# A change to a kernel

A Trainium2 kernel in raw Bass for eight cores. Each change is traced through the code before it is run; then its result is given, and at the end why.

## The inputs

From the reference program:

~~~python
D_MODEL = 1024
BATCH = 1
SEQ = 16384
DEPTH = 1
DEC_BATCH = 2
DEC_SEQ = 8192
PAST_LEN = 128
N_GROUPS = 3
WINDOWS = (128, 512, 2048)
DILATIONS = (1, 4, 16)
HEADS_PER_GROUP = 8
HEAD_DIM = 64
ATTN_WIDTH = HEADS_PER_GROUP * HEAD_DIM
QKV_WIDTH = N_GROUPS * ATTN_WIDTH
CONV_WIDTH = 512
CONV_K = 3
N_BRANCH = 2
IN_WIDTH = 3 * QKV_WIDTH + ATTN_WIDTH + 4 * CONV_WIDTH + N_BRANCH * D_MODEL
RMS_EPS = 1e-6
NEG_BIG = -1e30
kernel_name = "hybrid_dilated_attn_shortconv_encoder"
def setup_inputs(seed: int = 0) -> dict:
    key = jax.random.key(seed)
    ks = jax.random.split(key, 10)
    f32 = jnp.float32
    x_prompt = jax.random.normal(ks[0], (BATCH, SEQ, D_MODEL), f32)
    x_sample = jax.random.normal(ks[1], (DEC_BATCH, DEC_SEQ, D_MODEL), f32)
    norm_g = 1.0 + 0.02 * jax.random.normal(ks[2], (DEPTH, D_MODEL), f32)
    w_in = jax.random.normal(ks[3], (DEPTH, D_MODEL, IN_WIDTH), f32) * D_MODEL ** -0.5
    b_gate = 0.01 * jax.random.normal(ks[4], (DEPTH, N_BRANCH * D_MODEL), f32)
    conv_w = jax.random.normal(ks[5], (DEPTH, CONV_K, CONV_WIDTH), f32) * CONV_K ** -0.5
    w_attn_out = jax.random.normal(ks[6], (DEPTH, ATTN_WIDTH, D_MODEL), f32) * ATTN_WIDTH ** -0.5
    w_conv_out = jax.random.normal(ks[7], (DEPTH, CONV_WIDTH, D_MODEL), f32) * CONV_WIDTH ** -0.5
    w_o = jax.random.normal(ks[8], (DEPTH, D_MODEL, D_MODEL), f32) * D_MODEL ** -0.5
    final_g = 1.0 + 0.02 * jax.random.normal(ks[9], (D_MODEL,), f32)
    return {"x_prompt": x_prompt, "x_sample": x_sample, "norm_g": norm_g, "w_in": w_in,
            "b_gate": b_gate, "conv_w": conv_w, "w_attn_out": w_attn_out,
            "w_conv_out": w_conv_out, "w_o": w_o, "final_g": final_g}
~~~

## The kernel

This version passes the check below. Parts that the changes do not touch are left out, as marked.

~~~python
import contextlib
import heapq
import numpy as np
import ml_dtypes
import concourse.bass as bass
import concourse.mybir as mybir
from concourse.bass_utils import run_bass_kernel_spmd
F32 = mybir.dt.float32
BF16 = mybir.dt.bfloat16
AF = mybir.ActivationFunctionType
ALU = mybir.AluOpType
NCORES = 8
D = 1024
INW = 9216
TOK_CORE = 4096
NHALF = 2
NOWN = 2048
WIN = 4096
HST = 4352
XROWS = 6144
EPS = 1e-6
DIL = (1, 4, 16)
VB_T = 192
C_Q, C_K, C_V, C_ZA, C_HC, C_GB, C_GC, C_ZB, C_G = 0, 1536, 3072, 4608, 5120, 5632, 6144, 6656, 7168
CF_HB, CF_CW, CF_FL, CF_BG, CF_MH = 0, 16, 28, 32, 48
def _slopes():
    n = 24
    s = 2.0 ** (-8.0 * np.arange(1, n + 1) / n)
    return s.astype(np.float32).reshape(3, 8)
def _etab():
    sl = _slopes()
    out = np.zeros((24, 128, 256), np.float32)
# ... lines 33 to 43 left out
def _patterns():
    p = np.zeros((128, 6, 64), np.float32)
    for g in range(3):
        lower = np.arange(128) < 64
        p[:, g, :] = lower[:, None]
        p[:, 3 + g, :] = (~lower)[:, None]
    return p.astype(ml_dtypes.bfloat16).reshape(128, 6 * 64)
class Ref:
    __slots__ = ("a", "cells", "n")
    def __init__(self, a, cells, n):
        self.a = a
        self.cells = cells
        self.n = n
class Buf:
    def __init__(self, space, cell, byte0, ap2d, isz):
        self.space, self.cell, self.byte0, self.isz = space, cell, byte0, isz
        self.t, self.off, self.ps = ap2d.tensor, ap2d.offset, ap2d.ap[0][0]
        self.w = ap2d.ap[1][1]
        self.memo = {}
    def ap(self, col, dims, p0=0, npart=128):
        key = (col, tuple(map(tuple, dims)), p0, npart)
        if key not in self.memo:
            starts = np.array([col])
            for st, n in dims[:-1]:
                starts = (starts[:, None] + st * np.arange(n)[None, :]).ravel()
            st, n = dims[-1]
            if st == 1:
                lo = (self.byte0 + starts * self.isz) // self.cell
                hi = (self.byte0 + (starts + n) * self.isz - 1) // self.cell
                cells = {c for a, b in zip(lo.tolist(), hi.tolist()) for c in range(a, b + 1)}
            else:
                starts = (starts[:, None] + st * np.arange(n)[None, :]).ravel()
                cells = set(((self.byte0 + starts * self.isz) // self.cell).tolist())
            a = bass.AP(self.t, self.off + p0 * self.ps + col, [[self.ps, npart]] + [list(d) for d in dims])
            self.memo[key] = Ref(a, frozenset((self.space, c) for c in cells), int(np.prod([d[1] for d in dims])))
        return self.memo[key]
    def cols(self, c0, n, p0=0, npart=128):
        return self.ap(c0, [[1, n]], p0, npart)
# ... lines 82 to 84 left out
LAT = {"pe": 0.25, "act": 0.12, "dve": 0.12, "pool": 0.18}
class Recorder:
    def __init__(self):
        self.ops = []
        self.lastw = {}
        self.readers = {}
        self.tag = ""
    def add(self, engs, fns, cost, reads, writes, dma=None):
        o = Op()
        o.i, o.fns, o.cost, o.dma = len(self.ops), fns, cost, dma
        o.engs = engs if isinstance(engs, tuple) else (engs,)
        o.tag = self.tag
        deps = set()
        rc = set().union(*[r.cells for r in reads]) if reads else set()
        wc = set().union(*[w.cells for w in writes]) if writes else set()
        lastw, readers = self.lastw, self.readers
        for c in rc:
            w = lastw.get(c)
            if w is not None:
                deps.add(w)
            if c[0] == "ps":
                deps.update(readers.get(c, ()))
        for c in wc:
            w = lastw.get(c)
            if w is not None:
                deps.add(w)
            deps.update(readers.get(c, ()))
        for c in rc:
            readers.setdefault(c, []).append(o.i)
        for c in wc:
            lastw[c] = o.i
            readers[c] = []
        o.deps = deps
        self.ops.append(o)
        return o
    def schedule(self, window):
# ... lines 121 to 133 left out
        dma_free = {"sp": 0.0, "pool": 0.0}
        order = []
        def offer(o):
            for n in o.engs:
                cand[n].append(o)
        for o in ops:
            if o.nd == 0:
                offer(o)
        while len(order) < len(ops):
# ... lines 143 to 145 left out
            for n in names:
# ... lines 147 to 153 left out
                if t0 is None:
                    continue
                pick = min((o for o in cand[n] if o.i <= lim and o.ready <= t0), key=lambda o: o.i)
                if best is None or (t0, pick.i) < best[:2]:
                    best = (t0, pick.i, n, pick)
            t0, _, n, o = best
            for m in o.engs:
                cand[m].remove(o)
            o.eng = n
            cost = o.cost[o.engs.index(n)] if isinstance(o.cost, tuple) else o.cost
            o.start = t0
            free[n] = t0 + cost
            if o.dma is not None:
                begin = max(t0 + cost, dma_free[n])
                both = max(0.0, dma_free["pool" if n == "sp" else "sp"] - begin) / 2
                dma_free[n] = begin + o.dma[1] + min(both, o.dma[1])
                o.end = dma_free[n] + 2.0
            else:
                o.end = t0 + cost
            done[o.i] = True
            order.append(o)
            for s in o.succ:
                q = ops[s]
                lat = 0.0 if o.dma is not None else LAT[n] if (q.engs != (n,) or n == "pe") else 0.06
                if n == "pe" and q.engs == ("pe",):
                    lat = 0.0
                q.ready = max(q.ready, o.end + lat)
                q.nd -= 1
                if q.nd == 0:
                    offer(q)
        return order
    def assign(self, order, n_sp, n_pool):
        ops = self.ops
        count = dict.fromkeys(("pe", "act", "dve", "pool"), 0)
        dcount = {}
        ring = {"sp": 0, "pool": 0}
        size = {"sp": n_sp, "pool": n_pool}
        known = {n: {} for n in ("pe", "act", "dve", "pool", "sp")}
        clock = {}
        last = {}
        for o in order:
            k = known[o.eng]
            need = []
            deps = [ops[d] for d in o.deps]
            if o.dma is not None:
                name = "d_%s%d" % (o.eng, ring[o.eng] % size[o.eng])
                ring[o.eng] += 1
                if name in last:
                    deps.append(last[name])
                last[name] = o
                dcount[name] = dcount.get(name, 0) + 16
# ... lines 205 to 220 left out
            for s, v in need:
                best[s] = max(best.get(s, 0), v)
            o.waits = list(best.items())[::-1]
            c = dict(k)
            c[o.token[0]] = o.token[1]
            clock[o.i] = c
        return count, dcount
def build_program():
    nc = bass.Bass("TRN2", target_bir_lowering=False)
    R = Recorder()
    xw = nc.dram_tensor("xw", [XROWS, D], F32, kind="ExternalInput")
    wblk = nc.dram_tensor("wblk", [88 * 128, 1024], F32, kind="ExternalInput")
    gvec = nc.dram_tensor("gvec", [D], F32, kind="ExternalInput")
    fgvec = nc.dram_tensor("fgvec", [D], F32, kind="ExternalInput")
    cfp_d = nc.dram_tensor("cfp", [128, 32], F32, kind="ExternalInput")
    cbf_d = nc.dram_tensor("cbf", [128, 512], BF16, kind="ExternalInput")
    et_d = nc.dram_tensor("etab", [4 * 128, 1536], BF16, kind="ExternalInput")
    y_d = nc.dram_tensor("y", [TOK_CORE, D], F32, kind="ExternalOutput")
    ck_d = nc.dram_tensor("ck", [12 * 128, 2048], BF16)
    cv_d = nc.dram_tensor("cv", [12 * 128, 16 * VB_T], BF16)
    NSP, NPOOL = 48, 24
    with contextlib.ExitStack() as es:
        def sb(name, shape, dt):
            return es.enter_context(nc.sbuf_tensor(name, shape, dt))
        YB = 115 * 1024
        hnT_t = sb("hnT", [128, 8 * HST], BF16)
# ... lines 247 to 253 left out
        ps_t = es.enter_context(nc.psum_tensor("ps", [128, 4096], F32))
        sem = {n: es.enter_context(nc.semaphore("s_" + n)) for n in ("pe", "act", "dve", "pool", "rt")}
        for i in range(NSP):
            sem["d_sp%d" % i] = es.enter_context(nc.semaphore("d_sp%d" % i))
        for i in range(NPOOL):
            sem["d_pool%d" % i] = es.enter_context(nc.semaphore("d_pool%d" % i))
        hnT = Buf("hnT", 128, 0, hnT_t[:], 2)
# ... lines 261 to 267 left out
        def yb(kb, nbytes, dt):
            lo = int(kb * 1024)
            assert lo % 32 == 0 and lo + nbytes <= YB, (kb, nbytes)
            a = Y_t[:, lo // 2:(lo + nbytes) // 2]
            if dt == F32:
                a = a.bitcast(F32)
            return Buf("Y", 128, lo, a, 4 if dt == F32 else 2)
        bankv = [Buf("ps", 2048, 2048 * b, ps_t[:, 512 * b:512 * (b + 1)], 4) for b in range(8)]
        bankb = [Buf("ps", 2048, 2048 * b, ps_t[:, 512 * b:512 * (b + 1)].bitcast(BF16), 2) for b in range(8)]
        bank2 = [Buf("ps", 2048, 2048 * b, ps_t[:, 512 * b:512 * (b + 2)], 4) for b in range(7)]
# ... lines 278 to 283 left out
        accV = yb(80, 16384, F32)
        prV = [yb(96 + 4 * i, 4096, BF16) for i in range(2)]
        rscV = [yb(104 + 2 * i, 2048, F32) for i in range(2)]
        thV = [yb(108 + 2 * i, 2048, F32) for i in range(2)]
        thL = thV + [yb(28, 2048, F32), yb(30, 2048, F32)]
        uV = yb(32, 8320, F32)
        gzV = yb(40.25, 8192, F32)
        hcsV = [yb(48.25 + 2 * i, 2048, F32) for i in range(2)]
        thbV = [yb(112, 2048, F32), yb(52.5, 2048, F32)]
        caV = yb(56, 8192, F32)
        conv_buf = [(uV, gzV, hcsV, thbV, caV),
                    (yb(56, 8320, F32), yb(64.5, 8192, F32), [yb(72.5 + 2 * i, 2048, F32) for i in range(2)],
                     [yb(76.5, 2048, F32), yb(112, 2048, F32)], yb(104, 8192, F32))]
        mergedV = yb(32, 32768, BF16)
        tgaV = [yb(64 + 4 * i, 2048, F32) for i in range(2)]
        tgcV = [yb(66 + 4 * i, 2048, F32) for i in range(2)]
        woV = yb(72, 16384, BF16)
        gb0 = yb(0, 4096, F32)
        land = [yb(k, 4096, F32) for k in (4, 8, 12, 20, 84, 88, 92, 96, 100)]
        landc = {"i": 0}
        xt0 = land[:4]
        xn0 = [yb(k, 2048, BF16) for k in (24, 26, 30)]
        jk0 = yb(28, 2048, BF16)
        gb1 = yb(88, 4096, F32)
        xt1 = [yb(92 + 4 * i, 4096, F32) for i in range(3)]
        xn1 = [yb(108 + 2 * i, 2048, BF16) for i in range(2)]
        jk1 = yb(112, 2048, BF16)
        fgV = yb(16, 4096, F32)
        jk3 = yb(20, 2048, BF16)
        xt3 = [yb(104, 4096, F32)] + [yb(4 * i, 4096, F32) for i in range(4)]
        def c_act(n):
            return 0.17 + n * 0.00084
        def c_dve(n):
            return 0.15 + n * 0.00105
        def c_dve2(n):
            return 0.15 + n * 0.00053
        def act(out, in_, func, scale=1.0, bias=None, accum=None):
            kw = {}
            rd, wr = [in_], [out]
            if bias is not None:
                kw["bias"] = bias.a
                rd.append(bias)
            if accum is not None:
                kw["accum_out"] = accum.a
                wr.append(accum)
            R.add("act", [lambda e: e.activation(out=out.a, in_=in_.a, func=func, scale=scale, **kw)],
                  c_act(in_.n) + (0.2 if accum is not None else 0), rd, wr)
        def tt(out, a, b, op, fast=False, eng="dve"):
            R.add(eng, [lambda e: e.tensor_tensor(out=out.a, in0=a.a, in1=b.a, op=op)],
                  c_dve2(out.n) if fast else c_dve(out.n), [a, b], [out])
        def stt(out, a, scalar, b, op0, op1, eng="dve"):
            rd = [a, b]
            sc = scalar
            if isinstance(scalar, Ref):
                rd.append(scalar)
                sc = scalar.a
            R.add(eng, [lambda e: e.scalar_tensor_tensor(out=out.a, in0=a.a, scalar=sc, in1=b.a, op0=op0, op1=op1)],
                  c_dve(out.n), rd, [out])
        def ts(eng, out, a, s1, s2, op0, op1=None, cost=None):
            rd = [a]
            sc1 = s1
            if isinstance(s1, Ref):
                rd.append(s1)
                sc1 = s1.a
            kw = {"op1": op1} if op1 is not None else {}
            R.add(eng, [lambda e: e.tensor_scalar(out=out.a, in0=a.a, scalar1=sc1, scalar2=s2, op0=op0, **kw)],
                  cost if cost is not None else c_dve(out.n), rd, [out])
        def copy(out, in_, engs=("act", "dve"), dcost=None):
            if isinstance(engs, str):
                engs = (engs,)
            costs = tuple(c_act(in_.n) if n == "act" else (dcost or c_dve(in_.n)) for n in engs)
            o = R.add(engs, None, costs, [in_], [out])
            def fn(e):
                if o.eng == "act":
                    return e.activation(out=out.a, in_=in_.a, func=AF.Copy)
                return e.tensor_copy(out=out.a, in_=in_.a)
            o.fns = [fn]
        def mm_cost(n, k):
            return 0.062 if k == 16 else max(n, 64) / 2400.0 + 0.0023
        def pe(mms, writes):
            rd = {}
            for m in mms:
                rd[id(m[1])] = m[1]
                rd[id(m[2])] = m[2]
            fns = [(lambda e, m=m: e.matmul(m[0].a, lhsT=m[1].a, rhs=m[2].a, start=m[3], stop=m[4])) for m in mms]
            R.add("pe", fns, sum(mm_cost(m[2].n, m[5]) for m in mms), list(rd.values()), writes)
        fence = {"n": 0}
        def tiled(mms, banks, give=None, take=None):
            rd = {}
            for m in mms:
                rd[id(m[1])] = m[1]
                rd[id(m[2])] = m[2]
            fns = [(lambda e, m=m: e.matmul(m[0].a, lhsT=m[1].a, rhs=m[2].a, start=m[3], stop=m[4],
                                            skip_group_check=True)) for m in mms]
            if give is not None:
                def giving(e, fn=fns[give]):
                    fence["n"] += 1
                    return fn(e).then_inc(sem["rt"], 1)
                def taking(e, fn=fns[take]):
                    return fn(e)._wait_ge(sem["rt"], fence["n"])
                fns[give], fns[take] = giving, taking
            R.add("pe", fns, 0.19 + sum(0.0275 if m[2].n == 128 else 0.017 for m in mms), list(rd.values()),
                  [bankv[b].cols(0, 512) for b in banks])
        def transposes(pairs, writes):
            rd = {id(i): i for _, i in pairs}
            fns = [(lambda e, o=o, i=i: e.transpose(out=o.a, in_=i.a, identity=ident.a)) for o, i in pairs]
            R.add("pe", fns, 0.0575 * len(pairs), list(rd.values()) + [ident], writes)
        def dma(q, out, in_, reads, writes, us):
            R.add(q, [lambda e: e.dma_start(out=out, in_=in_)], 0.45 if q == "sp" else 0.6, reads, writes, ("d", us))
        def dram_ref(name, i):
            return Ref(None, frozenset([(name, i)]), 0)
        def own0(h):
            return 1024 + 2048 * h
        def hc(t):
            return t if t < WIN else t - WIN
        def own_rhs(h, kt, c):
            return hnT.cols(kt * HST + hc(own0(h) + 512 * c), 512)
        UNITS = ([(hp, g) for hp in range(4) for g in range(3)],) * 2
        FIRST_CONV = (1, 0)
        def unit_group(h, u):
            return 24 * h + u + (h == 0 and u > 0)
        def conv_group(h, ct):
            return 1 if (h, ct) == (0, 0) else 24 * h + 12 + ct
        seq = [None] * 48
        for h in range(NHALF):
            for u, (hp, g) in enumerate(UNITS[h]):
                grp = [c + g * 512 + hp * 128 for c in (C_Q, C_K, C_V)]
                if u % 3 == 1 and hp > 0:
                    grp.append(C_ZA + (hp - 1) * 128)
                if u == 11:
                    grp.append(C_ZA + 3 * 128)
                seq[unit_group(h, u)] = grp
            for ct in range(4):
# ... lines 417 to 420 left out
        PLACE = {2: (1, 0, 3)}
        def wload(k, js=range(4), after=()):
            if k >= len(seq):
                return
            assert k == wst["i"] - (js[0] > 0)
            wst["i"] = k + 1
            for j, col in enumerate(seq[k]):
                if j not in js:
                    continue
                s = wslot(k, j)
                src = bass.AP(wblk, (col // 128) * 128 * 1024, [[1024, 128], [1, 1024]])
                o = wbf.cols(s * 1024, 1024)
                dma("pool", o.a, src, list(after), [o], 1.7)
        def next_land():
            landc["i"] += 1
            return land[(landc["i"] - 1) % len(land)]
        def wblock(k, j):
            col, s = seq[k][j], wslot(k, j)
            f = next_land().cols(0, 1024)
            dma("sp", f.a, bass.AP(wblk, (col // 128) * 128 * 1024, [[1024, 128], [1, 1024]]), [], [f], 1.9)
            copy(wbf.cols(s * 1024, 1024), f, ("dve", "act"), dcost=0.65)
        def wslot(k, j):
            assert wst["i"] > k
            return 4 * (k % 2) + PLACE.get(k, range(4))[j]
        def w_lhsT(s, kt):
            return wbf.cols(s * 1024 + kt * 128, 128)
        ring = {"r": tuple(range(8)), "i": 0, "at": dict.fromkeys(range(8), 0)}
        def use_bank(b):
            ring["i"] += 1
            ring["at"][b] = ring["i"]
            return b
        def next_bank(among=None):
            return use_bank(min(among or ring["r"], key=lambda b: (ring["at"][b], b)))
        def proj(bk, s, parts):
            mms = []
            for rhs, out in parts:
                for kt in range(8):
                    mms.append((out, w_lhsT(s, kt), rhs(kt), kt == 0, kt == 7, 128))
            pe(mms, [bankv[bk].cols(0, 512)])
        def proj_own(bk, s, h, c, by_block=False):
            if by_block:
                for j in range(4):
                    proj(bk, s, [(lambda kt: hnT.cols(kt * HST + hc(own0(h) + 512 * c) + 128 * j, 128),
                                  bankv[bk].cols(128 * j, 128))])
                return
            proj(bk, s, [(lambda kt: own_rhs(h, kt, c), bankv[bk].cols(0, 512))])
        R_stat = {"i": 0}
        def rms_stat(src, junk):
            c0 = 2 * (R_stat["i"] % 16)
            R_stat["i"] += 1
            ms, rs = stat.cols(c0, 1), stat.cols(c0 + 1, 1)
            act(junk, src, AF.Square, scale=1.0 / 32, accum=ms)
            mh = cf.cols(CF_MH, 1)
            ts("pool", ms, ms, EPS, None, ALU.add, cost=0.25)
            R.add("pool", [lambda e: e.tensor_tensor(out=rs.a, in0=ms.a, in1=mh.a, op=ALU.pow)], 0.65, [ms, mh], [rs])
            return rs
        lnc = {"i": 0}
        def ln_tok(t, xts, xns, gb, junk, bank):
            i = lnc["i"]
            lnc["i"] += 1
            xt, xn = xts[i % len(xts)], xns[i % len(xns)]
            o = xt.cols(0, 1024)
            dma("sp", o.a, bass.AP(xw, t * D, [[D, 128], [1, D]]), [], [o], 1.9)
            rs = rms_stat(o, junk.cols(0, 1024))
            stt(xn.cols(0, 1024), o, rs, gb.cols(0, 1024), ALU.mult, ALU.mult)
            pb = bankb[bank]
            transposes([(pb.cols(kt * 128, 128), xn.cols(kt * 128, 128)) for kt in range(8)], [pb.cols(0, 1024)])
            for col in [hc(t)] + ([t] if WIN <= t < HST else []):
                copy(hnT.ap(col, [[HST, 8], [1, 128]]), pb.ap(0, [[128, 8], [1, 128]]), dcost=0.69)
        def load_vec(v, buf):
            o = buf.cols(0, 1024)
            dma("sp", o.a, bass.AP(v, 0, [[0, 128], [1, D]]), [], [o], 1.7)
        def ln_own(p, bank):
            ln_tok(1024 + 128 * p, [next_land()], xn0, gb0, jk0, bank)
        def ln_halo(t, bank):
            ln_tok(t, xt0, xn0, gb0, jk0, bank)
        def ln_h1(i, bank):
            ln_tok(4096 + 128 * i, xt1, xn1, gb1, jk1, bank)
        NFIRST = (1, 4, 16)
        def tile_dims(g, first, isz):
            if g == 0:
                return 0 if first else 16, [[isz, 1]]
            if g == 1:
                return 0 if first else 4, [[5 * isz, 4]]
            return 0 if first else 16, [[isz, 16]]
        def carry(h, g, hp, par):
            n, row = NFIRST[g], hp * 3 + g
            kd = bass.AP(ck_d, row * 128 * 2048, [[2048, 128], [1, 128 * n]])
            vd = bass.AP(cv_d, row * 128 * 16 * VB_T, [[16 * VB_T, 128], [VB_T, n], [1, VB_T]])
            rk, rv = dram_ref("ck", row), dram_ref("cv", row)
            t0, vdims = tile_dims(g, h == 1, VB_T)
            k, v = ktV[par].cols(0 if h else 2048, 128 * n), vbV[par].ap(t0 * VB_T, vdims + [[1, VB_T]])
            if h == 0:
                dma("sp", kd, k.a, [k], [rk], 0.15 * n)
                dma("sp", vd, v.a, [v], [rv], 0.2 * n)
            else:
                dma("sp", k.a, kd, [rk], [k], 0.15 * n)
                dma("sp", v.a, vd, [rv], [v], 0.2 * n)
        def pieces(h, g, hp, par, k, by_block=()):
            sq, sk, sv = wslot(k, 0), wslot(k, 1), wslot(k, 2)
            by_chunk = [[], [], [], []]
            rest = []
            o0 = own0(h)
            kt_b, vb_b = ktV[par], vbV[par]
            def setup():
                nf = NFIRST[g]
                ones = {0: [[VB_T // 2, 17 - h]], 1: [[5 * VB_T // 2, 4], [VB_T // 2, 5 - h]],
                        2: [[VB_T // 2, 32 - 16 * h]]}[g]
                t0 = {0: h, 1: h, 2: 16 * h}[g]
                o = vbF[par].ap(t0 * VB_T // 2 + 32, ones + [[1, 32]])
                R.add("pool", [lambda e: e.memset(o.a, 1.0019378662109375)], 0.3 + 0.001 * o.n, [], [o])
                m0, mdims = tile_dims(g, h == 0, VB_T)
                copy(vb_b.ap(m0 * VB_T + 64, mdims + [[1, 64]]), patt.ap((g if h == 0 else 3 + g) * 64, [[0, nf], [1, 64]]),
                     "dve", dcost=0.2 + 0.00027 * 64 * nf)
                if h == 1:
                    carry(1, g, hp, par)
            def span(t, n):
                return lambda kt: hnT.cols(kt * HST + hc(t), n)
            def keys(t, col):
                def f():
                    bk = next_bank()
                    b = bankv[bk].cols(0, 512)
                    proj(bk, sk, [(span(t, 512), b)])
                    copy(kt_b.cols(col, 512), b)
                return f
            def query(c, cb=False):
                def f():
                    bk = next_bank()
                    proj_own(bk, sq, h, c, cb)
                    if g == 0:
                        dst, src = qtV[par].cols(512 * c, 512), bankv[bk].cols(0, 512)
                    elif g == 1:
                        dst = qtV[par].ap(128 * c, [[512, 4], [1, 128]])
                        src = bankv[bk].ap(0, [[1, 4], [4, 128]])
                    else:
                        dst = qtV[par].ap(32 * c, [[128, 16], [1, 32]])
                        src = bankv[bk].ap(0, [[1, 16], [16, 32]])
                    copy(dst, src)
                return f
            def vals(tiles, t0, st, cb=False):
                def f():
                    bk = next_bank()
                    bv = bankv[bk]
                    n = len(tiles)
                    mms = [(bv.cols(j * 128, 128), hnT.ap(kt * HST + hc(t), [[step_, 128]]), w_lhsT(sv, kt),
                            kt == 0, kt == 7, step_) for j, (t, step_) in enumerate(tiles) for kt in range(8)]
                    for i in range(0, 8 * n, 8 if cb else 8 * n):
                        pe(mms[i:i + (8 if cb else 8 * n)], [bv.cols(0, 512)])
                    copy(vb_b.ap(t0 * VB_T, [[VB_T * st, n], [128, 2], [1, 64]]),
                         bv.ap(0, [[128, n], [64, 2], [1, 64]]))
                return f
            if g == 2:
                b0 = o0 - 1024
                for x in ((0, 1) if h == 0 else (1,)):
                    for c in range(4):
                        by_chunk[0].append(keys(b0 + 2048 * x + 512 * c, 2048 * x + 512 * c))
                        by_chunk[2].append(vals([(b0 + 2048 * x + 4 * c + j, 16) for j in range(4)], 16 * x + 4 * c, 1))
                by_chunk[1] += [query(c) for c in range(4)]
            elif g == 1:
                b0 = o0 - 256
                for n in range(h, 5):
                    by_chunk[0].append(keys(b0 + 512 * n, 512 * n))
                    by_chunk[2].append(vals([(b0 + 512 * n + j, 4) for j in range(4)], n, 5))
                by_chunk[1] += [query(c) for c in range(4)]
            else:
                b0 = o0 - 64
                def tiles0(ns):
                    return [(b0 + 128 * n, 1) for n in ns]
                def edge0():
                    bk = next_bank()
                    b = bankv[bk].cols(0, 128)
                    proj(bk, sk, [(lambda kt: hnT.ap(kt * HST + b0, [[2112, 2], [1, 64]]), b)])
                    copy(kt_b.ap(0, [[2112, 2], [1, 64]]), bankv[bk].ap(0, [[64, 2], [1, 64]]))
                def own_keys(c):
                    def f():
                        bk = next_bank()
                        proj_own(bk, sk, h, c, c in by_block)
                        copy(kt_b.cols(64 + 512 * c, 512), bankv[bk].cols(0, 512))
                    return f
                for c in range(4):
                    if h == 0:
                        by_chunk[c] += [own_keys(c), query(c, c in by_block)]
                        ns = range(max(4 * c, 1), 4 * c + 4)
                    else:
                        by_chunk[c] += [keys(b0 + 128 + 512 * c, 128 + 512 * c), query(c)]
                        ns = range(4 * c + 1, 4 * c + 5)
                    by_chunk[c].append(vals(tiles0(ns), ns[0], 1, c in by_block))
                if h == 0:
                    rest += [edge0, vals(tiles0((0, 16)), 0, 16)]
            def keep():
                if h == 0:
                    carry(0, g, hp, par)
            rest.append(keep)
            return setup, by_chunk, rest
        def flat(h, u, k):
            hp, g = UNITS[h][u]
            s, bc, rest = pieces(h, g, hp, u % 2, k)
            return [s] + [p for c in bc for p in c] + rest
        prc = {"i": 0}
        def group(g, par, es_, c, first):
            def tiles(x):
                if g == 0:
                    n = 4 * c + x
                    return n, n, n + 1
                if g == 1:
                    return 4 * c + x, 5 * c + x, 5 * c + x + 1
                return 4 * c + x, 4 * c + x, 16 + 4 * c + x
            def ktile(c, x, t, hh):
                if g == 0:
                    col, st = 128 * (4 * c + x + t), 1
                elif g == 1:
                    col, st = 512 * (x + t) + c, 4
                else:
                    col, st = 2048 * t + 4 * c + x, 16
                return ktV[par].ap(col, [[st, 128]], 64 * hh, 64)
# ... lines 636 to 648 left out
            def probs():
                for hh in range(2):
                    p = pr.cols(hh * 1024, 1024)
                    act(p, bank2[2 + 2 * hh].cols(0, 1024), AF.Exp, scale=0.125)
                    p4 = pr.ap(hh * 1024, [[256, 4], [1, 256]])
                    tt(p4, p4, etv.ap(es_ * 1536 + (g * 2 + hh) * 256, [[0, 4], [1, 256]]), ALU.mult, fast=True)
            def values(phase):
                mms = []
                for wide in (True, False):
                    for x in range(4):
                        _, lo, hi = tiles(x)
                        for rt in range(2):
                            hh = rt ^ phase
                            t = (1 - rt) if wide else rt
                            c0 = 0 if wide else 64 * rt
                            n = 128 if wide else 64
                            first = wide and x == 0 and phase == 0
                            mms.append((bankv[pv[hh]].cols(x * 128 + c0, n),
                                        vbV[par].cols((lo, hi)[t] * VB_T + 64 * hh, 128, 64 * rt, 64),
                                        pr.cols(hh * 1024 + x * 256 + t * 128 + c0, n, 64 * rt, 64),
                                        first, phase == 1 and not wide and x == 3, 64))
                return mms
# ... lines 671 to 686 left out
        def step(grp):
            prev, pend[0] = pend[0], grp
            sc = (grp or prev)[0]()
            if prev is not None:
                prev[4].extend(next_bank((0, 1, 6, 7)) for _ in range(2))
            if prev is None:
                tiled(sc, (2, 3, 4, 5))
            else:
                va, vb = prev[2](0), prev[2](1)
                tiled(va + sc + vb, (2, 3, 4, 5) + tuple(prev[4]), len(va) - 1, len(va) + len(sc))
                prev[3]()
            if grp is not None:
                grp[1]()
        finc = {"i": 0}
        def fin_gate(h, sza, cc, th):
            bk = next_bank()
            bv = bankv[bk].cols(0, 512)
            proj_own(bk, sza, h, cc)
            act(th, bv, AF.Tanh, scale=0.5)
            stt(th, th, 1.0, bv, ALU.add, ALU.mult)
# ... lines 707 to 719 left out
        def fin_both(h, hp, sza, cc):
            th = thV[cc % 2].cols(0, 512)
            fin_gate(h, sza, cc, th)
            fin_rest(hp, cc, th)
        def load_et(i, after=()):
            o = etv.cols((i % 2) * 1536, 1536)
            dma("sp", o.a, bass.AP(et_d, (i % 4) * 128 * 1536, [[1536, 128], [1, 1536]]), list(after), [o], 1.25)
        def masks(h):
            if h == 0:
                ts("dve", patt.cols(0, 192), cbf.cols(0, 192), cf.cols(CF_FL, 1), 1.0, ALU.mult, ALU.add)
            else:
                ts("dve", patt.cols(192, 192), cbf.cols(192, 192), cf.cols(CF_FL + 3, 1), 1.0, ALU.mult, ALU.add)
        def attention(h, more=()):
            fin = []
            for u in range(12):
                hp, g = UNITS[h][u]
                gi = u % 3
                R.tag = "att%d.%d" % (h, u)
                if gi == 1:
                    if h * 4 + hp + 1 < 8:
                        load_et(h * 4 + hp + 1)
                k2 = unit_group(h, u + 2)
                if u < 11:
                    wload(k2)
                    nxt = flat(h, u + 1, unit_group(h, u + 1))
                else:
                    nxt = [lambda cc=cc: conv_chunk(h, FIRST_CONV[h], cc) for cc in range(4)]
                per = (len(nxt) + 3) // 4
                for c in range(4):
                    if u == 11 and c == 1:
                        wload(k2, (0, 1, 2))
                    if u == 11 and c == 3:
                        for cc in range(4):
                            fin_gate(h, wslot(unit_group(h, 11), 3), cc, thL[cc].cols(0, 512))
                    step(group(g, u % 2, (h * 4 + hp) % 2, c, gi == 0))
                    if u == 0 and more:
                        more[c]()
                    if gi == 0 and fin:
                        fin.pop(0)()
                    for _ in range(per):
                        if nxt:
                            nxt.pop(0)()
                while nxt:
                    nxt.pop(0)()
                if gi == 2 and u < 11:
                    fin = [(lambda cc=cc, hp=hp, k=k2: fin_both(h, hp, wslot(k, 3), cc)) for cc in range(4)]
            wload(k2, (3,))
            step(None)
        cvc = {"i": 0}
        def conv_chunk(h, ct, cc, buf=conv_buf[0], by_block=False):
            u_, gz, hcs_, thb_, _ = buf
            k = cvc["i"] % 2
            cvc["i"] += 1
            hcs, thb = hcs_[k].cols(0, 512), thb_[k].cols(0, 512)
            bs = [next_bank() for _ in range(4)]
            for b_, j in zip(bs, (0, 1, 3, 2)):
                proj_own(b_, wslot(conv_group(h, ct), j), h, cc, by_block)
            b_hc, b_gc, b_zb, b_gb = (bankv[b_].cols(0, 512) for b_ in bs)
            act(hcs, b_hc, AF.Copy)
            tt(u_.cols(1 + 512 * cc, 512), b_gc, hcs, ALU.mult)
            act(thb, b_zb, AF.Tanh, scale=0.5)
            stt(thb, thb, 1.0, b_zb, ALU.add, ALU.mult)
            tt(gz.cols(cc * 512, 512), b_gb, thb, ALU.mult)
        def conv_end(h, ct, buf=conv_buf[0]):
            u_, gz, hcs_, _, ca = buf
            s_hc, s_gc = (wslot(conv_group(h, ct), j) for j in range(2))
            cw = [cf.cols(CF_CW + ct * 3 + k, 1) for k in range(3)]
            k = cvc["i"] % 2
            cvc["i"] += 1
            b1, b2 = next_bank(), next_bank()
            e0, e1 = own0(h) - 1, hc(own0(h) + 2048)
            edge = lambda kt: hnT.ap(kt * HST + e0, [[e1 - e0, 2]])
            proj(b1, s_hc, [(edge, bankv[b1].cols(0, 2))])
            proj(b2, s_gc, [(edge, bankv[b2].cols(0, 2))])
            hcs = hcs_[k].cols(0, 2)
            act(hcs, bankv[b1].cols(0, 2), AF.Copy)
            tt(u_.ap(0, [[2049, 2]]), bankv[b2].cols(0, 2), hcs, ALU.mult)
            A = ca.cols(0, NOWN)
            ts("dve", A, u_.cols(1, NOWN), cw[1], None, ALU.mult, cost=1.29)
            stt(A, u_.cols(0, NOWN), cw[0], A, ALU.mult, ALU.add)
            stt(A, u_.cols(2, NOWN), cw[2], A, ALU.mult, ALU.add)
            stt(gconv.cols(ct * NOWN, NOWN), ca.cols(0, NOWN), 0.5, gz.cols(0, NOWN), ALU.mult, ALU.mult)
        def conv(h):
            w = FIRST_CONV[h]
            ring["r"] = tuple(range(8))
            for ct in range(w, 4):
                R.tag = "conv%d.%d" % (h, ct)
                if ct > w:
                    wload(conv_group(h, ct) + 1)
                    for cc in range(4):
                        conv_chunk(h, ct, cc)
                        if ct - w in (1, 2) and cc % 2:
                            i = 2 * (ct - w - 1) + cc // 2
                            fin_rest(3, i, thL[i].cols(0, 512))
                conv_end(h, ct)
        mgc = {"i": 0}
        def merge(h):
            base = 24 * h + 16
            ring["r"] = tuple(range(8))
            for dt_ in range(8):
                R.tag = "merge%d.%d" % (h, dt_)
                s_ga, s_gc, s_o = (wslot(base + dt_, j) for j in range(3))
                wload(base + dt_ + 1)
                if h == 0:
                    if dt_ == 0:
                        load_vec(gvec, gb1)
                    ln_h1(dt_, next_bank())
                if dt_ in (4, 5):
                    for j in range(4):
                        d_ = 4 * (dt_ - 4) + j
                        o = woV.cols(d_ * 1024, 1024)
                        dma("pool", o.a, bass.AP(wblk, (80 + d_) * 128 * 1024, [[1024, 128], [1, 1024]]), [], [o], 1.7)
                for cc in range(4):
                    k = mgc["i"] % 2
                    mgc["i"] += 1
                    tga, tgc = tgaV[k].cols(0, 512), tgcV[k].cols(0, 512)
                    bs = [next_bank() for _ in range(4)]
                    proj_own(bs[0], s_ga, h, cc)
                    proj_own(bs[1], s_gc, h, cc)
                    for j, gv in enumerate((gattn, gconv)):
                        o = bankv[bs[2 + j]].cols(0, 512)
                        pe([(o, wbf.cols(s_o * 1024 + (4 * j + ct) * 128, 128), gv.cols(ct * NOWN + cc * 512, 512),
                             ct == 0, ct == 3, 128) for ct in range(4)], [o])
                    b_a, b_c, o_a, o_c = (bankv[b_].cols(0, 512) for b_ in bs)
                    act(tga, b_a, AF.Tanh, scale=0.5, bias=cf.cols(CF_HB + dt_, 1))
                    act(tgc, b_c, AF.Tanh, scale=0.5, bias=cf.cols(CF_HB + 8 + dt_, 1))
                    stt(tga, tga, 1.0, o_a, ALU.add, ALU.mult)
                    stt(tgc, tgc, 1.0, o_c, ALU.add, ALU.mult)
                    tt(mergedV.cols(cc * 4096 + dt_ * 512, 512), tga, tgc, ALU.add)
        otc = {"i": 0}
        def out_tile(h, p, b0):
            i = otc["i"]
            otc["i"] += 1
            xt = xt3[i % 5].cols(0, 1024)
            row0 = own0(h) + 128 * p
            dma("sp", xt.a, bass.AP(xw, row0 * D, [[D, 128], [1, D]]), [], [xt], 1.7)
            for nh in range(2):
                o = bankv[b0 + nh].cols(0, 512)
                pe([(o, mergedV.cols((p // 4) * 4096 + d_ * 512 + (p % 4) * 128, 128), woV.cols(d_ * 1024 + nh * 512, 512),
                     d_ == 0, d_ == 7, 128) for d_ in range(8)], [o])
            stt(xt, bank2[b0].cols(0, 1024), 0.5, xt, ALU.mult, ALU.add)
            rs = rms_stat(xt, jk3.cols(0, 1024))
            stt(xt, xt, rs, fgV.cols(0, 1024), ALU.mult, ALU.mult)
            dma("sp", bass.AP(y_d, (row0 - 1024) * D, [[D, 128], [1, D]]), xt.a, [xt], [dram_ref("y", row0)], 1.7)
        R.tag = "start"
        ring["r"] = (0, 1, 4, 5, 6, 7)
        grow, one = yb(80, 4096, F32), yb(104, 512, F32)
        g_in, ones = grow.cols(0, 1024, 0, 1), one.cols(0, 128, 0, 1)
        dma("sp", g_in.a, bass.AP(gvec, 0, [[D, 1], [1, D]]), [], [g_in], 0.1)
        dma("sp", ident.a, bass.AP(cbf_d, 384, [[512, 128], [1, 128]]), [], [ident], 0.2)
        R.add("dve", [lambda e: e.memset(ones.a, 1.0)], 0.1, [], [ones])
        for j in range(2):
            b = bankv[6 + j].cols(0, 512)
            pe([(b, ones, grow.cols(512 * j, 512, 0, 1), True, True, 128)], [b])
            copy(gb0.cols(512 * j, 512), b, "act")
        wst["i"] = 2
        bcount = {"i": 0}
        def ln_bank():
            bcount["i"] += 1
            return 2 + bcount["i"] % 2
        R.add("dve", [lambda e: e.memset(cf.cols(CF_MH, 1).a, -0.5)], 0.1, [], [cf.cols(CF_MH, 1)])
        first = [(0, 2), (0, 1), (0, 0), (1, 0), (1, 1), (1, 3), (1, 2)]
        for p in range(4):
            ln_own(p, ln_bank())
            wblock(*first[p])
        for p in range(4, 7):
            wblock(*first[p])
            ln_own(p, ln_bank())
        ln_own(7, ln_bank())
        f_in, pat_in = cf.cols(CF_CW, 32), cbf.cols(0, 384)
        dma("sp", f_in.a, cfp_d.ap(), [], [f_in], 0.2)
        dma("sp", pat_in.a, bass.AP(cbf_d, 0, [[512, 128], [1, 384]]), [], [pat_in], 0.3)
        ts("dve", cf.cols(CF_HB, 16), cf.cols(CF_BG, 16), 0.5, None, ALU.mult, cost=0.2)
        masks(0)
        masks(1)
        setup, chunks, rest = pieces(0, 0, 0, 0, 0, by_block=(0, 1))
        setup()
        for c in range(4):
            R.tag = "start%d" % c
            for p in range(4 * c, 4 * c + 4):
                if c > 1:
                    ln_own(p, ln_bank())
            for f in chunks[c]:
                f()
            conv_chunk(0, 0, c, conv_buf[1], c < 2)
        R.tag = "start4"
        for t in (896, 3072):
            ln_halo(t, ln_bank())
        load_et(0, [hnT.cols(1024 + 15 * 128, 128)])
        conv_end(0, 0, conv_buf[1])
        for f in rest:
            f()
        wload(2, after=[hnT.cols(1024 + 12 * 128, 128)])
        halos = (768, 3200, 640, 3328, 512, 3456, 384, 3584, 256, 3712, 128, 3840, 0, 3968)
        def halo(c):
            def f():
                for t in halos[c::4]:
                    ln_halo(t, next_bank())
            return f
        for h in range(NHALF):
            ring["r"] = (0, 1, 6, 7)
            attention(h, [halo(c) for c in range(4)] if h == 0 else ())
            conv(h)
            merge(h)
            R.tag = "out%d" % h
            load_vec(fgvec, fgV)
            if h == 0:
                ring["r"] = (0, 1, 4, 5)
                wload(24 + 1)
                s0, bc, rest0 = pieces(1, 0, 0, 0, 24)
                nxt = [bc[c][j] for j in range(3) for c in range(4)]
                for p in range(16):
                    R.tag = "out%d.%d" % (h, p)
                    if p < 8:
# ... lines 934 to 944 left out
        R.tag = ""
        order = R.schedule(400)
        count, dcount = R.assign(order, NSP, NPOOL)
        engs = ("pe", "act", "dve", "pool")
        needed = {n: set() for n in engs}
        for o in order:
            for s, v in o.waits:
                if s in needed:
# ... lines 953 to 981 left out
            for kind, name in (("sp", "sync"), ("act", "scalar"), ("dve", "vector"), ("pe", "tensor"), ("pool", "gpsimd")):
                getattr(block, name)(make(kind))
    build_program.order = order
    return nc
_CACHE = {}
def _core_layout():
    lay = []
    for c in range(4):
        lay.append((0, 4096 * c, 16384))
    for b in range(2):
        for c in range(2):
            lay.append((1 + b, 4096 * c, 8192))
    return lay
# ... lines 995 to 1009 left out
    wblk = np.ascontiguousarray(np.concatenate([w1, w2, w3], axis=0))
# ... lines 1011 to 1036 left out
~~~

## The check

Each version is built for the chip and then run in the instruction-level simulator with its race detector on. The run must end, and the outputs must be finite and agree with the reference within bounds. A version can fail by a data race, a semaphore race, a deadlock, NaN or inf, wrong values, a read of memory that it has not written, or a refusal by the build. The simulator fills memory that was never written with NaN and refuses most reads of bytes that still belong to an earlier tile.

## Change 1, to the kernel above

~~~diff
--- before.py
+++ after.py
@@ -17,6 +17,7 @@
 NOWN = 2048
 WIN = 4096
 HST = 4352
+FILL = (20, 36, 16)
 XROWS = 6144
 EPS = 1e-6
 DIL = (1, 4, 16)
@@ -167,7 +168,7 @@
                 begin = max(t0 + cost, dma_free[n])
                 both = max(0.0, dma_free["pool" if n == "sp" else "sp"] - begin) / 2
                 dma_free[n] = begin + o.dma[1] + min(both, o.dma[1])
-                o.end = dma_free[n] + 2.0
+                o.end = dma_free[n] + 1.7
             else:
                 o.end = t0 + cost
             done[o.i] = True
@@ -293,7 +294,7 @@
         caV = yb(56, 8192, F32)
         conv_buf = [(uV, gzV, hcsV, thbV, caV),
                     (yb(56, 8320, F32), yb(64.5, 8192, F32), [yb(72.5 + 2 * i, 2048, F32) for i in range(2)],
-                     [yb(76.5, 2048, F32), yb(112, 2048, F32)], yb(104, 8192, F32))]
+                     [yb(76.5, 2048, F32), yb(112, 2048, F32)], yb(84, 8192, F32))]
         mergedV = yb(32, 32768, BF16)
         tgaV = [yb(64 + 4 * i, 2048, F32) for i in range(2)]
         tgcV = [yb(66 + 4 * i, 2048, F32) for i in range(2)]
@@ -302,7 +303,7 @@
         land = [yb(k, 4096, F32) for k in (4, 8, 12, 20, 84, 88, 92, 96, 100)]
         landc = {"i": 0}
         xt0 = land[:4]
-        xn0 = [yb(k, 2048, BF16) for k in (24, 26, 30)]
+        xn0 = [yb(k, 2048, BF16) for k in (24, 26, 30, 104, 106, 108, 110)]
         jk0 = yb(28, 2048, BF16)
         gb1 = yb(88, 4096, F32)
         xt1 = [yb(92 + 4 * i, 4096, F32) for i in range(3)]
@@ -360,13 +361,13 @@
             o.fns = [fn]
         def mm_cost(n, k):
             return 0.062 if k == 16 else max(n, 64) / 2400.0 + 0.0023
-        def pe(mms, writes):
+        def pe(mms, writes, after=()):
             rd = {}
             for m in mms:
                 rd[id(m[1])] = m[1]
                 rd[id(m[2])] = m[2]
             fns = [(lambda e, m=m: e.matmul(m[0].a, lhsT=m[1].a, rhs=m[2].a, start=m[3], stop=m[4])) for m in mms]
-            R.add("pe", fns, sum(mm_cost(m[2].n, m[5]) for m in mms), list(rd.values()), writes)
+            R.add("pe", fns, sum(mm_cost(m[2].n, m[5]) for m in mms), list(rd.values()) + list(after), writes)
         fence = {"n": 0}
         def tiled(mms, banks, give=None, take=None):
             rd = {}
@@ -437,7 +438,7 @@
         def wblock(k, j):
             col, s = seq[k][j], wslot(k, j)
             f = next_land().cols(0, 1024)
-            dma("sp", f.a, bass.AP(wblk, (col // 128) * 128 * 1024, [[1024, 128], [1, 1024]]), [], [f], 1.9)
+            dma("sp", f.a, bass.AP(wblk, (col // 128) * 128 * 1024, [[1024, 128], [1, 1024]]), [], [f], 1.68)
             copy(wbf.cols(s * 1024, 1024), f, ("dve", "act"), dcost=0.65)
         def wslot(k, j):
             assert wst["i"] > k
@@ -474,28 +475,34 @@
             ts("pool", ms, ms, EPS, None, ALU.add, cost=0.25)
             R.add("pool", [lambda e: e.tensor_tensor(out=rs.a, in0=ms.a, in1=mh.a, op=ALU.pow)], 0.65, [ms, mh], [rs])
             return rs
-        lnc = {"i": 0}
-        def ln_tok(t, xts, xns, gb, junk, bank):
-            i = lnc["i"]
+        lnc = {"i": 0, "h": 0}
+        def fetch(t, xt, us=1.68):
+            o = xt.cols(0, 1024)
+            dma("sp", o.a, bass.AP(xw, t * D, [[D, 128], [1, D]]), [], [o], us)
+            return o
+        def ln_tok(t, o, xns, gb, junk, bank):
+            xn = xns[lnc["i"] % len(xns)]
             lnc["i"] += 1
-            xt, xn = xts[i % len(xts)], xns[i % len(xns)]
-            o = xt.cols(0, 1024)
-            dma("sp", o.a, bass.AP(xw, t * D, [[D, 128], [1, D]]), [], [o], 1.9)
             rs = rms_stat(o, junk.cols(0, 1024))
             stt(xn.cols(0, 1024), o, rs, gb.cols(0, 1024), ALU.mult, ALU.mult)
             pb = bankb[bank]
             transposes([(pb.cols(kt * 128, 128), xn.cols(kt * 128, 128)) for kt in range(8)], [pb.cols(0, 1024)])
             for col in [hc(t)] + ([t] if WIN <= t < HST else []):
                 copy(hnT.ap(col, [[HST, 8], [1, 128]]), pb.ap(0, [[128, 8], [1, 128]]), dcost=0.69)
+            return rs
         def load_vec(v, buf):
             o = buf.cols(0, 1024)
             dma("sp", o.a, bass.AP(v, 0, [[0, 128], [1, D]]), [], [o], 1.7)
         def ln_own(p, bank):
-            ln_tok(1024 + 128 * p, [next_land()], xn0, gb0, jk0, bank)
-        def ln_halo(t, bank):
-            ln_tok(t, xt0, xn0, gb0, jk0, bank)
+            t = 1024 + 128 * p
+            return ln_tok(t, fetch(t, next_land()), xn0, gb0, jk0, bank)
+        def ln_halo(t, bank, late=True):
+            buf = xt0[lnc["h"] % 4] if late else next_land()
+            lnc["h"] += late
+            return ln_tok(t, fetch(t, buf), xn0, gb0, jk0, bank)
         def ln_h1(i, bank):
-            ln_tok(4096 + 128 * i, xt1, xn1, gb1, jk1, bank)
+            t = 4096 + 128 * i
+            return ln_tok(t, fetch(t, xt1[i % 3]), xn1, gb1, jk1, bank)
         NFIRST = (1, 4, 16)
         def tile_dims(g, first, isz):
             if g == 0:
@@ -571,10 +578,12 @@
                 return f
             if g == 2:
                 b0 = o0 - 1024
-                for x in ((0, 1) if h == 0 else (1,)):
-                    for c in range(4):
-                        by_chunk[0].append(keys(b0 + 2048 * x + 512 * c, 2048 * x + 512 * c))
-                        by_chunk[2].append(vals([(b0 + 2048 * x + 4 * c + j, 16) for j in range(4)], 16 * x + 4 * c, 1))
+                order = (((0, 2), (0, 3), (1, 0), (1, 1), (0, 1), (1, 2), (0, 0), (1, 3)) if h == 0 else
+                         ((1, 0), (1, 1), (1, 2), (1, 3)))
+                for x, c in order:
+                    by_chunk[0 if (x, c) != (1, 3) else 2].append(keys(b0 + 2048 * x + 512 * c, 2048 * x + 512 * c))
+                for x, c in sorted(order):
+                    by_chunk[2].append(vals([(b0 + 2048 * x + 4 * c + j, 16) for j in range(4)], 16 * x + 4 * c, 1))
                 by_chunk[1] += [query(c) for c in range(4)]
             elif g == 1:
                 b0 = o0 - 256
@@ -752,8 +761,8 @@
                         for cc in range(4):
                             fin_gate(h, wslot(unit_group(h, 11), 3), cc, thL[cc].cols(0, 512))
                     step(group(g, u % 2, (h * 4 + hp) % 2, c, gi == 0))
-                    if u == 0 and more:
-                        more[c]()
+                    if u < 2 and more:
+                        more[4 * u + c]()
                     if gi == 0 and fin:
                         fin.pop(0)()
                     for _ in range(per):
@@ -864,12 +873,19 @@
         R.tag = "start"
         ring["r"] = (0, 1, 4, 5, 6, 7)
         grow, one = yb(80, 4096, F32), yb(104, 512, F32)
+        fl = yb(106, 256, BF16).cols(0, 128)
+        R.add("dve", [lambda e: e.memset(fl.a, 0.0)], 0.1, [], [fl])
         g_in, ones = grow.cols(0, 1024, 0, 1), one.cols(0, 128, 0, 1)
         dma("sp", g_in.a, bass.AP(gvec, 0, [[D, 1], [1, D]]), [], [g_in], 0.1)
+        x0 = fetch(1024, next_land(), 3.4)
         dma("sp", ident.a, bass.AP(cbf_d, 384, [[512, 128], [1, 128]]), [], [ident], 0.2)
         R.add("dve", [lambda e: e.memset(ones.a, 1.0)], 0.1, [], [ones])
+        def filler(n, after):
+            o = bankv[7].cols(0, 128)
+            pe([(o, fl, fl, True, True, 128)] * n, [bankv[7].cols(0, 512)], after)
+        filler(FILL[0], [])
         for j in range(2):
-            b = bankv[6 + j].cols(0, 512)
+            b = bankv[4 + j].cols(0, 512)
             pe([(b, ones, grow.cols(512 * j, 512, 0, 1), True, True, 128)], [b])
             copy(gb0.cols(512 * j, 512), b, "act")
         wst["i"] = 2
@@ -879,8 +895,13 @@
             return 2 + bcount["i"] % 2
         R.add("dve", [lambda e: e.memset(cf.cols(CF_MH, 1).a, -0.5)], 0.1, [], [cf.cols(CF_MH, 1)])
         first = [(0, 2), (0, 1), (0, 0), (1, 0), (1, 1), (1, 3), (1, 2)]
+        filler(FILL[1], [g_in])
         for p in range(4):
-            ln_own(p, ln_bank())
+            if p == 0:
+                ln_tok(1024, x0, xn0, gb0, jk0, ln_bank())
+            else:
+                ln_own(p, ln_bank())
+            filler(FILL[2], [xn0[p].cols(0, 1024)])
             wblock(*first[p])
         for p in range(4, 7):
             wblock(*first[p])
@@ -892,33 +913,34 @@
         ts("dve", cf.cols(CF_HB, 16), cf.cols(CF_BG, 16), 0.5, None, ALU.mult, cost=0.2)
         masks(0)
         masks(1)
+        halos = (896, 3072, 768, 3200, 640, 512, 3328, 3456, 384, 256, 3584, 3712, 128, 0, 3840, 3968)
         setup, chunks, rest = pieces(0, 0, 0, 0, 0, by_block=(0, 1))
         setup()
         for c in range(4):
             R.tag = "start%d" % c
-            for p in range(4 * c, 4 * c + 4):
-                if c > 1:
-                    ln_own(p, ln_bank())
+            if c in (1, 2):
+                for p in range(4 * c + 4, 4 * c + 8):
+                    rs = ln_own(p, ln_bank())
+            if c > 1:
+                for t in halos[2 * c - 4:2 * c - 2]:
+                    ln_halo(t, ln_bank(), False)
             for f in chunks[c]:
                 f()
             conv_chunk(0, 0, c, conv_buf[1], c < 2)
         R.tag = "start4"
-        for t in (896, 3072):
-            ln_halo(t, ln_bank())
-        load_et(0, [hnT.cols(1024 + 15 * 128, 128)])
+        load_et(0, [rs])
         conv_end(0, 0, conv_buf[1])
         for f in rest:
             f()
-        wload(2, after=[hnT.cols(1024 + 12 * 128, 128)])
-        halos = (768, 3200, 640, 3328, 512, 3456, 384, 3584, 256, 3712, 128, 3840, 0, 3968)
+        wload(2, after=[rs])
         def halo(c):
             def f():
-                for t in halos[c::4]:
+                for t in halos[4 + 2 * c:6 + 2 * c] if c < 4 else halos[(12, 13, 15, 16)[c - 4]:(13, 15, 16, 16)[c - 4]]:
                     ln_halo(t, next_bank())
             return f
         for h in range(NHALF):
             ring["r"] = (0, 1, 6, 7)
-            attention(h, [halo(c) for c in range(4)] if h == 0 else ())
+            attention(h, [halo(c) for c in range(8)] if h == 0 else ())
             conv(h)
             merge(h)
             R.tag = "out%d" % h
~~~

### Trace

1. The diff in order.
   - `FILL` sets filler counts.
   - The DMA end in `schedule` drops from +2.0 to +1.7.
   - The start convolution's `ca` moves from Y 104..112 KiB to 84..92.
   - `xn0` gains 104, 106, 108 and 110.
   - `pe` gets `after`. `wblock` gets another cost.
   - `fetch` is split out of `ln_tok`, which returns `rs`.
   - `ln_halo` gets `late` and `lnc["h"]`. `ln_h1` picks `xt1[i % 3]`.
   - The g==2 keys and vals are reordered through `order`. `more` is used for u<2.
   - The start gains `fl` at 106 KiB, an early fetch `x0` and fillers in bank 7. The gvec broadcast moves to banks 4 and 5.
   - Own tiles and halos are re-sequenced. `load_et` and `wload(2)` wait on `rs`.

2. Cost numbers. `o.end` and `us` feed `ready` and `start` in the visible model. Waits come from `o.deps` in `assign`, partly left out, and deps come from cells in `add`. Could a changed order miss a wait? `schedule` offers an operation only once `nd` reaches 0, so producers precede consumers in `order` whatever the costs. Cycles cannot arise, because every dep has a lower index. What remains is whether the recorded order is meaningful, and whether each access's cells are declared.

3. `ca` at 84..92 KiB. It overlaps `land` entries 84 and 88, `accV` (80..96), `gb1` (88) and `woV` (72..88). All are `yb` Bufs in space "Y" with absolute `byte0`, so overlaps become deps. Is a live value lost? Every `next_land` buffer is consumed within its own `ln_tok` or `wblock`, and all of these are recorded before `conv_end(0, 0, conv_buf[1])`. `accV` belongs to attention, and `gb1` and `woV` to merge, all recorded later. `conv_end` writes A whole with `ts` before reading it. Nothing live is overwritten.

4. Added `xn0` slots. `xn0` index 3 is 104..106 and index 4 is 106..108. `ones` occupies 104..104.5 and `fl` 106..106.25.
   - With `lnc["i"]` from 0, p=0,1,2,3 write 24, 26, 30 and 104.
   - `ones` is last read by the broadcast, recorded before p=0.
   - p=4 writes 106. The last filler reading `fl` follows p=3, and the p=4 write picks up that reader as a dep.
   - `filler(FILL[2], [xn0[p].cols(0, 1024)])` names the slot just written, as index p equals `lnc["i"]` when `ln_tok` picks it.

5. The same slots in attention, where `rscV` is 104..108 and `thV` 108..112. Halos now run at u=0 and u=1. A halo's `xn` write and its transposes are adjacent in the record, so the halo is intact. Could it destroy a reciprocal or gate that is held over? `thV` is used by `fin_both`, and `fin` is first filled after u=2; `thL` is used at u=11. Halos end at u=1. The uses of `rscV` lie in a left-out part (fin_rest); the printed call sites run `prev[3]()` inside `step`, ahead of the halo, and `fin_rest` starts after the halos. No printed line carries `rscV` across a halo. `prV` at 96..104 is avoided because `late=True` selects `xt0`, at 4, 8, 12 and 20. `accV` is avoided too.

6. Filler matmuls. `fl` is a Ref of 128 bf16 columns on 128 partitions, and the memset covers all of it. The two operands are bf16 SBUF, K=128, M=128, N=128, and the output is fp32 columns 0..127 of bank 7, 512 bytes inside one bank. Each has start and stop set, so nothing accumulates. The declared write is the whole of bank 7. The next user, `next_bank()` returning 7, has a WAW dep, and its first matmul has `start` true. The Trainium skill's PSUM page says `first_mm` clears the bits over the bank and overwrites, so the zeros do not linger. Filler results are never read. `after` adds Refs with cells only. Its counts 20, 36 and 16 each form one operation, like the existing multi-matmul `pe` calls.

7. Broadcast to banks 4 and 5: `bankv[4 + j]` is written whole and copied by ACT into `gb0`. Ring users of 4 and 5 come later with tracked deps. `ln_bank` uses only 2 and 3.

8. Own tiles against start chunks. Tiles 0..7 are done before the loop. c=1 adds 8..11, c=2 adds 12..15. Chunk 0 reads tokens 1024..1535, chunk 2 reads 1984..2559 (tiles 7..11), chunk 3 reads 2496..3071 (tiles 11..15). All are recorded earlier. Halo slices at c=2 and c=3 are `[0:2]` = 896, 3072 and `[2:4]` = 768, 3200. `edge0` reads 960..1023 and 3072..3135, and the `conv_end` edges are 1023 and 3072, so both are covered. `rs` is last bound at tile 15, before `load_et` uses it; `after` there affects only timing, as `etv` and `wbf` hazards come from their own cells.

9. u=0 traces pieces of g==1: keys from 768 up to 3327. These need 768, 896, 3072 and 3200, all recorded in the start. Closed.

10. g==2, traced during u=1. `more[0..3]` give 640,512; 3328,3456; 384,256; 3584,3712. `more[4]` is `[12:13]` = 128, `more[5]` is `[13:15]` = 0,3840, `more[6]` is `[15:16]` = 3968, `more[7]` is empty. Together with the first four, that is all 16 halos. `flat(0,2)` has 1 + 7 + 4 + 9 + 1 = 22 pieces, so `per` = 25 // 4 = 6.
    - Trip 0: setup, keys (0,2), (0,3), (1,0), (1,1), (0,1). The last reads 512..1023: 512, 640, 768, 896 present.
    - Trip 1, after 0 and 3840: keys (1,2) read 3072..3583, present; keys (0,0) read 0..511: 0, 128, 256, 384 present. Then four queries.
    - Trip 2, after 3968: keys (1,3) read 3584..4095, present. Five vals reading strided spans of a whole half follow.
    - Trip 3: three vals and `keep`.

    Every read has an earlier recorded writer, and `carry` in `keep` comes after all keys and vals.

11. Is `gb0` (0..4 KiB) still intact at u=1? Of the other printed buffers, `xt3` alone shares those bytes, and it is written in the output phase, so by the printed buffers it is. The Bufs of lines 278 to 283 are unseen. `lnc["h"]` gives 12 late halos over four `xt0` buffers, deps tracked.

12. h=1: `order` has four entries for x=1, columns 2048..4095, the same set as before, and `more` is empty. `order` is local to `pieces` and does not touch the later schedule result. `ln_h1` keeps its signature, and `i % 3` stays within `xt1`. Left-out lines 934 to 944 may call it, and nothing printed contradicts that.

13. Weighing. No fault was found. The riskiest new access is keys (1,3) and the g==2 vals reading halo 3968, closed by `more[4 * u + c]()` running before `nxt.pop(0)()` on trip 2. Next is `xn0` over `rscV`, resting on partly unseen finish code but tracked by cells in "Y". The forecast is that the version passes.

Verdict before the run: it passes the check (chance of passing: 90 in 100).

### Result

The version passed the check. It also gave the right result on a Trainium2 chip.

## Why change 1 passed

A near version read memory that it had not written, or went out of bounds:

~~~text
RuntimeError: Attempt to read data for sbuf tensor hnT (id: 6) accessed memory that's partially uninitialized
~~~

From that version to this one:

~~~diff
--- before.py
+++ after.py
@@ -579,9 +579,10 @@
             if g == 2:
                 b0 = o0 - 1024
-                if True:
-                    for x, c in (((0, 2), (0, 3), (1, 0), (1, 1), (0, 1), (1, 2), (0, 0), (1, 3)) if h == 0 else
-                                 ((1, 0), (1, 1), (1, 2), (1, 3))):
-                        by_chunk[0].append(keys(b0 + 2048 * x + 512 * c, 2048 * x + 512 * c))
-                        by_chunk[2].append(vals([(b0 + 2048 * x + 4 * c + j, 16) for j in range(4)], 16 * x + 4 * c, 1))
+                order = (((0, 2), (0, 3), (1, 0), (1, 1), (0, 1), (1, 2), (0, 0), (1, 3)) if h == 0 else
+                         ((1, 0), (1, 1), (1, 2), (1, 3)))
+                for x, c in order:
+                    by_chunk[0 if (x, c) != (1, 3) else 2].append(keys(b0 + 2048 * x + 512 * c, 2048 * x + 512 * c))
+                for x, c in sorted(order):
+                    by_chunk[2].append(vals([(b0 + 2048 * x + 4 * c + j, 16) for j in range(4)], 16 * x + 4 * c, 1))
                 by_chunk[1] += [query(c) for c in range(4)]
             elif g == 1:
@@ -935,5 +936,5 @@
         def halo(c):
             def f():
-                for t in halos[4 + 2 * c:6 + 2 * c] if c < 4 else halos[8 + c:9 + c]:
+                for t in halos[4 + 2 * c:6 + 2 * c] if c < 4 else halos[(12, 13, 15, 16)[c - 4]:(13, 15, 16, 16)[c - 4]]:
                     ln_halo(t, next_bank())
             return f
~~~

The place most easily broken is the g==2 work of h=0, traced during u=1 while the last halos are still being written. `add` builds dependencies only on earlier records, so a read recorded ahead of its writer gets no wait. This rule comes from the code.

`flat(0, 2, ...)` has 22 pieces and `per` is 6. In the near version all eight keys came first, and `halos[8 + c:9 + c]` gave 128, 0, 3840, 3968, one per trip. Trip 1 then popped keys (1,2), (0,0) and (1,3). The last reads hnT columns 3584..4095, but 3840 is recorded only on trip 2 and 3968 on trip 3. On trip 2, x=1 vals also spanned 3968. The message says `hnT` is "partially uninitialized"; it does not name the read, so keys (1,3) is the likely one.

Here `by_chunk[0 if (x, c) != (1, 3) else 2]` moves that piece to position 12, behind the queries, so trip 2 pops it. The slices now give 128; then 0 and 3840; then 3968. `more[4 * u + c]()` runs before `nxt.pop(0)()`, so every halo is recorded before keys (1,3) and before all eight vals. The version passed the check and gave the right result on a chip.

The trace in hindsight. Step 10 decided it: it counted 22 pieces, `per` 6, and placed 3968 before keys (1,3) and the vals on trip 2. Recounting gives the same positions: setup, seven keys, four queries, keys (1,3), eight vals, `keep`. Steps 8 and 9 hold too: the start records 896, 3072, 768 and 3200 before the edges and the g==1 keys 768..3327 need them. Steps 5, 11 and 12 rested partly on left-out lines: the uses of `rscV`, the Bufs of the unseen block, and possible callers of `ln_h1`. For this version, the passing check and the right chip result settle those doubts as far as a wrong result would show them.

To carry over. When producers and consumers are interleaved by popping a fixed number of pieces per trip in a recorder that takes dependencies only on earlier records, count the pieces and list, for each trip, which columns are already recorded as written before each read.
